# A change to a kernel

A Trainium2 kernel in raw Bass. Each change is traced through the code before it is run; then its result is given, and at the end why.

## The inputs

From the reference program:

~~~python
D_MODEL = 1024
BATCH = 1
SEQ = 512
DEPTH = 1
GRID_W = 64
D_MIX = D_MODEL
EPS = 1e-6
CONV_W = 256
CONV_K = 3
NA_HEADS = 4
NA_DH = 64
NA_W = NA_HEADS * NA_DH
NA_KH = 8
NA_KW = 16
GDN_HEADS = 4
GDN_DK = 128
GDN_DV = 128
GDN_W = GDN_HEADS * GDN_DV
GDN_CONV_K = 3
GDN_CHUNK = 64
GDN_QKV = 2 * GDN_HEADS * GDN_DK + GDN_W
IN_SPLITS = (CONV_W, CONV_W, CONV_W, NA_W, NA_W, NA_W, GDN_QKV, GDN_W, 2 * GDN_HEADS, 2 * GDN_HEADS)
D_IN = 3 * CONV_W + 3 * NA_W + GDN_QKV + GDN_W + 4 * GDN_HEADS
N_GROUPS = 4
EXPERTS_PER_GROUP = 8
N_EXPERTS = N_GROUPS * EXPERTS_PER_GROUP
TOP_K = 2
D_EXPERT = 512
MOE_BLOCK = 256
CHUNK = 64
GM_BLOCK = 128
GM_GROUP_DIM = 128
GM_WIDTH = D_MODEL
GM_GROUPS = GM_WIDTH // GM_GROUP_DIM
HG_DK = 128
HG_DV = 128
HG_HEADS = D_MODEL // 128
HG_KWIDTH = HG_HEADS * HG_DK
HG_WIDTH = HG_HEADS * HG_DV
HG_CHUNK = 16
D_FF = -((-8 * D_MODEL) // (3 * 256)) * 256
PLE_DIM = 256
ALPHA = (2.0 * DEPTH) ** 0.25
BETA = (8.0 * DEPTH) ** -0.25
def setup_inputs(seed=0):
    out = dict(first_inputs(seed))
    for name, value in second_inputs(seed + 1).items():
        if name != "x":
            out[name + "_2"] = value
    for name, value in third_inputs(seed + 2).items():
        if name != "x":
            out[name + "_3"] = value
    return out
def setup_inputs(seed=0):
    import zlib
    import numpy as np
    out = dict(_drawn_inputs(seed))
    spreads = {}
    factors = {'gdn_norm_w': 2.909,
     'router_group_b': 4.058,
     'router_expert_b': 3.47,
     'post_norm1_3': 8.0,
     'conv_b_3': 2.783,
     'conv_ln_g_3': 2.692,
     'conv_b_out_3': 2.743,
     'lambda_q1_3': 8.0,
     'lambda_k1_3': 6.316,
     'head_norm_3': 3.004,
     'pre_norm2_3': 2.756}
    for name, (base, spread) in spreads.items():
        noise = np.random.default_rng([zlib.crc32(name.encode()), seed]).standard_normal(out[name].shape)
        drawn = base * np.exp(spread * noise) if base else spread * noise
        out[name] = __import__('jax').numpy.asarray(drawn.astype(out[name].dtype))
    for name, factor in factors.items():
        out[name] = (out[name] * factor).astype(out[name].dtype)
    return out
~~~

## The kernel

This version passes the check below. Parts that the changes do not touch are left out, as marked.

~~~python
from collections import namedtuple
from contextlib import ExitStack
import concourse.bass as bass
from concourse import mybir
ALU = mybir.AluOpType
ACT = mybir.ActivationFunctionType
AX_X = mybir.AxisListType.X
F32 = mybir.dt.float32
R = mybir.dt.float32r
I32 = mybir.dt.int32
U32 = mybir.dt.uint32
P = 128
T = 512
TT = T // P
D = 1024
KD = D // P
# ... lines 17 to 19 left out
NA_H, NA_DH, GRID, NA_ROWS = 4, 64, 64, 8
# ... lines 21 to 34 left out
DIFF_H = 8
# ... lines 36 to 58 left out
NORMS = ("n1", "n2", "n3", "ln0", "ln1", "ln2", "pre1", "conv_ln", "post1", "pre2", "post2")
SHIFTED = ("n1", "n2", "ln0", "ln1", "ln2", "pre1", "conv_ln", "pre2")
CENTERED = ("ln0", "ln1", "ln2", "conv_ln")
# ... lines 62 to 109 left out
    def cols(c0, n, step=512):
# ... lines 111 to 191 left out
RING = 4
def build(nc, w, out):
    L, order = plan(w)
    ctx = ExitStack()
    with ctx:
# ... lines 197 to 201 left out
        def signal(name):
            return sem(CHAIN_OF[name][0])
        def seen(name, value):
            chain, base = CHAIN_OF[name]
            return sem(chain), base + value
# ... lines 207 to 227 left out
        ring = overlaid("ring", [P, RING, KD * 512], [1] * RING)
# ... lines 229 to 236 left out
        bank = [ctx.enter_context(nc.psum_tensor(f"bank{i}", [P, 512], F32)) for i in range(8)]
# ... lines 238 to 240 left out
        def sq(name):
            return square[:, SQ[name], :]
# ... lines 243 to 254 left out
        def then(ins, name, n=1):
# ... lines 256 to 260 left out
            def step(ins):
                eng.wait_ge(sem(name), then(ins, name))
# ... lines 263 to 447 left out
        def norm_at(n, what, v):
            shifted = [m for m in NORMS if m in SHIFTED]
            centered = [m for m in NORMS if m in CENTERED]
            rows_ = [m for m in NORMS if m != "n3"]
            among, per = {"squared": (NORMS, KD), "summed": (NORMS, KD), "std": (NORMS, 1), "rstd": (NORMS, 1),
                          "scaled": (rows_, KD), "out": (shifted, KD), "mean": (centered, 1),
                          "centered": (centered, KD)}[what]
            return sem(f"norm_{what}"), among.index(n) * per + v
        def keep_busy(pe, n, b):
            for _ in range(n):
                pe.matmul(bank[b][:], sq("ones"), square[:, 0:4, :].rearrange("p a n -> p (a n)"), start=True, stop=True)
# ... lines 459 to 462 left out
        def norm_sum(pe, n, k, squares):
            pe.wait_ge(*norm_at(n, "squared", k + 1))
# ... lines 465 to 476 left out
        def norm_square(eng, n, k, src, squares):
            if k >= 2:
                eng.wait_ge(*norm_at(n, "summed", k - 1))
# ... lines 480 to 488 left out
        def square_add(dve, n, k, acc):
            dve.wait_ge(*norm_at(n, "squared", k + 1))
# ... lines 491 to 496 left out
        def sum_last(pe, n):
            pe.wait_ge(*norm_at(n, "squared", KD))
# ... lines 499 to 510 left out
        def norm_root(act, n, rstd, e, src=None):
            act.wait_ge(*norm_at(n, "summed", KD))
            act.activation(rstd, bank[4][:] if src is None else src, ACT.Ln, bias=e).then_inc(sem("norm_std"), 1)
            act.wait_ge(*norm_at(n, "std", 1))
            act.activation(rstd, rstd, ACT.Exp, scale=-0.5).then_inc(sem("norm_rstd"), 1)
        def norm_act(act, n, src, squares, rstd, e, shift=None, dst=None, ready=(), func=ACT.Identity,
# ... lines 517 to 521 left out
            for k in range(KD) if not squared else ():
                if n in CENTERED:
                    act.wait_ge(*norm_at(n, "centered", k + 1))
# ... lines 525 to 534 left out
            if n in SHIFTED:
                for k in range(KD):
                    act.wait_ge(*norm_at(n, "scaled", k + 1))
# ... lines 538 to 540 left out
                    act.activation(out, dst(k), func, bias=shift(k)).then_inc(sem("norm_out"), 1)
# ... lines 542 to 545 left out
        def norm_dve(dve, n, src, rstd, gain, dst, xc=None, ready=(), between=None,
# ... lines 547 to 549 left out
            if n in CENTERED:
                dve.wait_ge(*norm_at(n, "mean", 1))
# ... lines 552 to 559 left out
            dve.wait_ge(*norm_at(n, "rstd", 1))
# ... lines 561 to 569 left out
        X = lambda k: x[:, k, :]
        Hn = lambda k: h[:, k, :]
        W = lambda i: A[:, i, :]
        nv = A[:, 10:12, :].rearrange("p a (b n) -> p (a b) n", b=2)
        bias = A[:, 36:44, :].rearrange("p a n -> p (a n)").rearrange("p (h n) -> p h n", h=NA_H)
# ... lines 575 to 607 left out
        def ada_diag(dve, g):
# ... lines 609 to 613 left out
            dve.tensor_reduce(mod_raw[:, j:j + 4], heads(t), AX_X, ALU.add).then_inc(signal("ada_summed_up"), 1)
        def ada_sum(dve, g, cond, step, ks=range(KD)):
# ... lines 616 to 810 left out
        def in_low(dve, k):
            dve.wait_ge(*norm_at("n1", "out", k + 1))
# ... lines 813 to 855 left out
        score_bank = lambda v, s: bank[(4, 1)[v % 2] + s]
# ... lines 857 to 862 left out
        def na_pe(pe):
            def scores(v):
                i, q = na_pairs[v]
                if v >= 2:
                    pe.wait_ge(*seen("na_scored", v - 1))
                for s, r in enumerate(HEADS2):
                    mm = pe.matmul(score_bank(v, s)[:], W(6 + i)[r, q * P:(q + 1) * P], W(8 + i)[r, :],
                                   start=True, stop=True)
                mm.then_inc(signal("na_scores"), 1)
# ... lines 872 to 901 left out
        def na_dve(dve):
# ... lines 903 to 910 left out
            for v, (i, q) in enumerate(na_pairs):
# ... lines 912 to 915 left out
                for s in range(2):
                    ins = dve.scalar_tensor_tensor(na_biased(v)[:, s, :], score_bank(v, s)[:], NA_DH ** -0.5,
                                                   bias[:, 2 * i + s, at:at + T], ALU.mult, ALU.add)
                then(ins, "na_scored")
                dve.wait_ge(*seen("na_scored", v + 1))
                dve.tensor_reduce(max2(v), na_biased(v), AX_X, ALU.max, negate=True).then_inc(signal("na_max"), 1)
# ... lines 922 to 924 left out
        def na_act(act):
# ... lines 926 to 937 left out
            for v in range(len(na_pairs)):
# ... lines 939 to 941 left out
                for s in range(2):
                    ins = act.activation(probs2(v, s), na_biased(v)[:, s, :], ACT.Exp, bias=max2(v)[:, s:s + 1],
                                         accum_out=sum2(v)[:, s:s + 1])
# ... lines 945 to 962 left out
        def scratch(d, i):
# ... lines 964 to 967 left out
            return ring[:, 2 + d, i * T:(i + 1) * T]
# ... lines 969 to 989 left out
        def gdn_norm_act(act):
            act.wait_ge(*seen("y_conv", 2))
            act.preload_act_table_set("natural_log_exp_and_others")
            def log(j):
                act.wait_ge(*seen("l2_summed", j + 1))
                act.activation(W(28 + j), bank[4 + j % 2][:], ACT.Ln, bias=eps).then_inc(sem("l2_logged"), 1)
# ... lines 996 to 1003 left out
            for j in range(2 * GH):
                act.activation(W(28 + j), W(28 + j), ACT.Exp, scale=-0.5).then_inc(signal("l2_std"), 1)
# ... lines 1006 to 1010 left out
        def gdn_softplus_act(act):
# ... lines 1012 to 1017 left out
            step(act.activation(sp, sp, ACT.Exp, scale=-1.0))
            act.activation(sp, sp, ACT.Ln, bias=one).then_inc(signal("gate_softplus"), 1)
            act.activation(tmp[:, 64:72], row("gdn_a_log", 8), ACT.Exp).then_inc(signal("gate_softplus"), 1)
            act.activation(beta, ab[:, :, 8:16], ACT.Sigmoid).then_inc(signal("gate_softplus"), 1)
        def gdn_sums_act(act):
            act.wait_ge(*seen("gate_sums", 1))
            act.activation(small[:, 160:192], bank[4][:, 0:32], ACT.Copy).then_inc(signal("gate_exp"), 1)
            act.activation(tmp[:, 96:160], bank[4][:, 0:64], ACT.Exp).then_inc(signal("gate_exp"), 1)
            act.activation(small[:, 256:320], bank[4][:, 64:128], ACT.Exp).then_inc(signal("gate_exp"), 1)
# ... lines 1027 to 1069 left out
        def gdn_turn_act(act):
            act.wait_ge(*seen("l2_done", 2 * GH))
            for a in range(2):
                ins = act.activation(h[:, 4 * a:4 * a + 4, :].rearrange("p a (g n) -> p (a g) n", n=P), spread(sq("ident"), 16), ACT.Copy, scale=0.0)
# ... lines 1074 to 1147 left out
        def mask_act(act, b, d):
# ... lines 1149 to 1153 left out
            act.activation(W(20 + d), bank[2 + d][:], ACT.Exp).then_inc(signal("row_exp"), 1)
            act.activation(own(W(44 + d)), own(W(44 + d)), ACT.Exp).then_inc(signal("decay"), 1)
# ... lines 1156 to 1323 left out
        out_high = lambda slot: ring[:, 3, (3 + 2 * slot) * T:(5 + 2 * slot) * T]
        MIXED = (0, 1, 2, 3, 12, 13, 14, 15)
        mixed_high = lambda k: ring[:, 2, (3 + k) * T:(4 + k) * T] if k < 4 else Hn(k)
        def scan_act(act):
            for i in range(GN):
                if i == 1:
                    act.wait_ge(*seen("scan_zero", 2))
                for g in range(2):
# ... lines 1332 to 1334 left out
                    for jj in range(2):
                        j = 2 * g + jj
                        ins = act.activation(v_new[:, j * P:(j + 1) * P], bank[g][:, (2 + jj) * P:(3 + jj) * P], ACT.Copy,
                                             scale=beta_step[:, i, j:j + 1])
# ... lines 1339 to 1363 left out
        def gdn_out_act(act):
# ... lines 1365 to 1368 left out
            for j in range(GH):
                act.wait_ge(*seen("gdn_summed", j + 1))
                act.activation(W(20 + j), bank[4 + j][:], ACT.Ln, bias=eps, scale=1.0 / GD)\
                    .then_inc(sem("gdn_logged"), 1)
            act.wait_ge(sem("gdn_logged"), GH)
            for j in range(GH):
                act.activation(W(20 + j), W(20 + j), ACT.Exp, scale=-0.5).then_inc(signal("gdn_std"), 1)
# ... lines 1376 to 1455 left out
        def tokens_pe(pe):
            pe.wait_ge(sem("route_in"), 32)
            for k in range(KD):
                pe.wait_ge(*norm_at("n2", "out", k + 1))
# ... lines 1460 to 1479 left out
            keep_busy(pe, 12, 0)
# ... lines 1481 to 1491 left out
        def tokens_act2(act):
            act.wait_ge(sem("logit_rows"), 1)
            act.activation(logit_rows, bank[5][0:36, :], ACT.Copy).then_inc(sem("logit_rows_here"), 1)
            for i in range(2 * TT):
                if i == 5:
                    act.wait_ge(*seen("route_sub", 1))
                    act.activation(gexp, gexp, ACT.Exp).then_inc(signal("route_exp"), 1)
# ... lines 1499 to 1504 left out
            act.activation(r1, r1, ACT.Exp).then_inc(signal("route_exp"), 1)
        def route_dve(dve):
# ... lines 1507 to 1533 left out
            step(dve.tensor_reduce(gtop, t4(gexp), AX_X, ALU.add))
# ... lines 1535 to 1565 left out
            step(dve.tensor_reduce(rank, e32(prod), AX_X, ALU.add))
# ... lines 1567 to 1569 left out
            step(dve.tensor_reduce(r_order, e32(wide), AX_X, ALU.add))
# ... lines 1571 to 1583 left out
            step(dve.tensor_reduce(n_spill, prod.rearrange("p (e n) -> p e n", n=8), AX_X, ALU.add))
# ... lines 1585 to 1592 left out
            step(dve.tensor_reduce(got, each, AX_X, ALU.add))
# ... lines 1594 to 1599 left out
            step(dve.tensor_reduce(up_to, reach, AX_X, ALU.add))
# ... lines 1601 to 1616 left out
            step(dve.tensor_reduce(rank[:, 0:1], n_pairs, AX_X, ALU.add))
# ... lines 1618 to 1628 left out
            step(dve.tensor_reduce(row0(table_f)[:, 0:32], e32w, AX_X, ALU.add))
            e32s = row0(wide)[:, 0:512].rearrange("p (s n) -> p s n", n=32)
            step(dve.tensor_tensor(e32s, spread(row0(iota)[:, 0:16], 32, at=2), spread(row0(spill_end), 16), ALU.is_ge))
            step(dve.tensor_reduce(row0(table_f)[:, 32:48], e32s, AX_X, ALU.add))
            step(dve.tensor_scalar(row0(table_f), row0(table_f), float(N_EXP - 1), None, ALU.min))
            dve.tensor_copy(table_i, row0(table_f)).then_inc(sem("route_table"), 1)
        moe_w = lambda s, i: (ring[:, i, :] if s == 0 and i < 3 else
                              ring[:, 3, :] if i == 0 else
# ... lines 1637 to 1696 left out
        def moe_pe(pe):
# ... lines 1698 to 1715 left out
            def into(i, j, shares, weights=moe_w, loaded=None):
# ... lines 1717 to 1721 left out
                for k in range(KD):
                    for s, own_ in shares:
                        mm = pe.matmul(bank[4 + j][own_, :], rows_t[:, k * P + own_.start:k * P + own_.stop],
                                       weights(s, j)[:, k * T:(k + 1) * T], start=(k == 0), stop=(k == KD - 1))
                mm.then_inc(sem(("moe_gated", "moe_upped")[j]), 1)
            def down(i, shares):
# ... lines 1728 to 1737 left out
                for h_ in range(2):
                    for f in range(4):
                        for s, own_ in shares:
                            mm = pe.matmul(bank[h_][own_, :], hid_t[:, f * P + own_.start:f * P + own_.stop],
                                           wt[s][:, f, h_ * T:(h_ + 1) * T], start=(f == 0), stop=(f == 3))
                mm.then_inc(sem("moe_downed"), 1)
            keep_busy(pe, 6, 0)
# ... lines 1745 to 1764 left out
        def moe_dve(dve):
# ... lines 1766 to 1781 left out
            def outward(i):
# ... lines 1783 to 1788 left out
                for c in range(2):
                    s = slice(c * T, (c + 1) * T)
# ... lines 1791 to 1809 left out
        def moe_act(act):
            n = pairs(act)
            act.sem_inc(sem("moe_rows_t"), 1)
            def rows_copy(i):
                act.wait_ge(sem("moe_rows_turned"), i + 2)
                for c in range(2):
                    ins = act.activation(rows_t[:, c * T:(c + 1) * T], bank[2 + c][:], ACT.Copy)
# ... lines 1817 to 1821 left out
            def out(i):
                act.wait_ge(sem("moe_downed"), i)
                act.wait_ge(sem("moe_now"), i)
                for c in range(2):
                    ins = act.activation(parts(moe_y_hi[:, c * T:(c + 1) * T]), bank[c][:], ACT.Copy, scale=slot_now[:, 1:2])
# ... lines 1827 to 1845 left out
        def sum_apart(pe, n, squares, out):
            for k in range(KD):
                pe.wait_ge(*norm_at(n, "squared", k + 1))
# ... lines 1849 to 1854 left out
        def n3_ln0_act(act):
            act.preload_act_table_set("natural_log_exp_and_others")
            for k in range(KD):
                act.wait_ge(*norm_at("ln0", "centered", k + 1))
# ... lines 1859 to 1883 left out
        def block1_pe(pe):
# ... lines 1885 to 1899 left out
            keep_busy(pe, 5, 4)
# ... lines 1901 to 1941 left out
        def block1_dve(dve):
# ... lines 1943 to 1959 left out
            norm_dve(dve, "n1", X, n1_r, lambda k: mod[:, 8 + k:9 + k], Hn, between=modulation,
# ... lines 1961 to 2003 left out
        def block2_loads(act):
            act.wait_ge(*norm_at("n3", "squared", 1))
# ... lines 2006 to 2120 left out
        def gmlp_act(act):
# ... lines 2122 to 2128 left out
            for j, tile in enumerate(tiles_of(*L["u2"])):
                split_high(act, gm_slices[10 + j], gm_high)
                b = read_tile(act, tile, j == 0)
                act.activation(W(8 + j), b[:], ACT.Gelu_apprx_tanh, bias=col("b_in_2", j)).then_inc(sem("tile_read"), 1)
                if j == 2:
                    act.wait_ge(*seen("v_moments", TT))
                    act.activation(v_rstd, moments[:, :, 1], ACT.Sqrt, bias=ln_eps).then_inc(signal("v_std"), 1)
# ... lines 2136 to 2142 left out
            for j, tile in enumerate(tiles_of(*L["ga2"])):
# ... lines 2144 to 2148 left out
                act.activation(W(42 + j % 2), b[:], ACT.Sigmoid, bias=col("b_in_2", 48 + j))\
# ... lines 2150 to 2157 left out
        def hg_own(j, i):
            return ring[:, L["i2"][j % 2].slot, i * T:(i + 1) * T]
# ... lines 2160 to 2162 left out
        hg_levels = lambda j: ring[:, L["i2"][j % 2].slot, 2 * T:5 * T]
# ... lines 2164 to 2176 left out
        def lb_act(act):
            act.wait_ge(*seen("lb_diff", 2))
            act.activation(lb, small[:, 152:160], ACT.Sigmoid).then_inc(signal("lb"), 1)
            act.activation(one_less_lb, small[:, 152:160], ACT.Sigmoid, scale=-1.0).then_inc(signal("lb"), 1)
# ... lines 2181 to 2217 left out
        def exps_within(act, j):
            act.wait_ge(*seen("hg_b", 2 * j + 1))
            act.activation(hg_q0(j), hg_b16(j), ACT.Exp).then_inc(signal("hg_exp"), 1)
            act.activation(hg_k0(j), hg_b16(j), ACT.Exp, scale=-1.0).then_inc(signal("hg_exp"), 1)
            act.wait_ge(*seen("hg_b", 2 * j + 2))
            act.activation(hg_start(j), hg_b128(j), ACT.Exp).then_inc(signal("hg_exp"), 1)
            act.activation(decays[:, 4 * j:4 * j + 4], hg_b128(j).rearrange("p (a n) -> p a n", n=P)[:, :, P - 1],
                           ACT.Exp).then_inc(signal("hg_exp"), 1)
        def exps_between(act, j):
            act.wait_ge(*seen("hg_d", 2 * j + 1))
            act.activation(hg_levels(j), hg_levels(j), ACT.Exp).then_inc(signal("hg_exp"), 1)
            act.wait_ge(*seen("hg_d", 2 * j + 2))
            act.activation(hg_end(j), hg_end(j), ACT.Exp).then_inc(signal("hg_exp"), 1)
        def hg_in_act(act):
# ... lines 2232 to 2234 left out
            for j, tile in enumerate(tiles_of(*L["f2"])):
                split_high(act, fqi_slices[j + 2], fqi_high)
                b = read_tile(act, tile)
                act.activation(W(8 + j), b[:], ACT.Sigmoid, bias=neg_bf[:, j:j + 1], scale=-1.0)
                act.activation(W(16 + j), b[:], ACT.Sigmoid, bias=col("b_in_2", 24 + j)).then_inc(sem("tile_read"), 1)
# ... lines 2240 to 2242 left out
            for j, tile in enumerate(tiles_of(*L["q2"])):
                split_high(act, fqi_slices[10 + j], fqi_high)
                b = read_tile(act, tile)
                act.activation(W(24 + j), b[:], ACT.Silu, bias=col("b_in_2", 16 + j)).then_inc(sem("tile_read"), 1)
# ... lines 2247 to 2288 left out
        def in_pairs(pe, g, m, rhs, between, first=None):
# ... lines 2290 to 2292 left out
            for i in range(4):
# ... lines 2294 to 2300 left out
                between(i)
# ... lines 2302 to 2308 left out
        def hg_pe(pe):
            project_split(pe, fq_slices, fqi_high, X, Hn, first=lambda k: pe.wait_ge(*seen("x0_moved", k + 1)))
            project_tokens_split(pe, i_slices, fqi_high, X, Hn, lambda k: None)
            def scores(j):
                pe.wait_ge(*seen("hg_qk", j + 1))
                for b in range(TT):
                    c = slice(b * P, (b + 1) * P)
                    pe.matmul(bank[4][:, c], hg_k0(j)[:, c], hg_q0(j)[:, c], start=True, stop=True)
                for i, span in enumerate(SPANS):
                    for at in range(0, T, span):
                        mid, r = at + span // 2, at % P
                        mm = pe.matmul(bank[4][r:r + span // 2, mid:at + span], hg_level(j, i)[:, at:mid],
                                       hg_level(j, i)[:, mid:at + span], start=True, stop=True)
                mm.then_inc(signal("hg_scored"), 1)
# ... lines 2323 to 2342 left out
            def head_of(j):
                def between(i):
                    if i == 1:
                        scores(j)
# ... lines 2347 to 2349 left out
                return between
            def sums_of(m):
                def between(i):
# ... lines 2353 to 2358 left out
                return between
# ... lines 2360 to 2435 left out
        def hg_act(act):
# ... lines 2437 to 2439 left out
            for j, tile in enumerate(tiles_of(*L["g2"])):
# ... lines 2441 to 2451 left out
                act.activation(h[:, j, :], b[:], ACT.Identity, bias=col("b_in_2", 40 + j)).then_inc(sem("tile_read"), 1)
            out_copy(HH - 1)
            def log(j):
                act.wait_ge(*seen("hg_summed", j + 1))
                act.activation(hg_r(j), bank[4 + j % 2][:], ACT.Ln, bias=eps, scale=1.0 / P).then_inc(sem("hg_logged"), 1)
# ... lines 2457 to 2466 left out
            for j in range(HH):
                act.activation(hg_r(j), hg_r(j), ACT.Exp, scale=-0.5).then_inc(signal("hg_std"), 1)
# ... lines 2469 to 2471 left out
            for j, tile in enumerate(tiles_of(*L["gb2"])):
                b = read_tile(act, tile)
                act.activation(W(16 + j), b[:], ACT.Sigmoid, bias=col("b_in_2", 56 + j)).then_inc(sem("tile_read"), 1)
# ... lines 2475 to 2518 left out
        def shift0_step(pe, k):
            if k == 0:
                pe.wait_ge(*norm_at("ln1", "std", 1))
# ... lines 2522 to 2543 left out
        def ffn2_pe(pe):
            ffn2_early_pe(pe)
            project_begin(pe, ffn_next, ffn_next_high, Hn, x_low, lambda k: shift0_step(pe, k) or norm_at("ln1", "out", k + 1),
# ... lines 2547 to 2570 left out
        def ffn2_act(act):
            for j, tile in enumerate(tiles_of(*L["pg2"])):
                if j < 2:
# ... lines 2574 to 2576 left out
                    act.activation(W(22 + j), W(22 + j), ACT.Sigmoid, bias=gate_bias[:, j:j + 1])\
                        .then_inc(sem("gate_rooted"), 1)
                else:
# ... lines 2580 to 2582 left out
                    act.activation(W(22 + j), b[:], ACT.Sigmoid, bias=col("b_ple_gate_2", j)).then_inc(sem("tile_read"), 1)
                act.wait_ge(*seen("x1_split", j + 1))
                act.activation(X(j), X(j), ACT.Identity, bias=col("ln1_b_2", j)).then_inc(sem("x1_shifted"), 1)
# ... lines 2586 to 2604 left out
            for j, s in enumerate(down_slices):
# ... lines 2606 to 2612 left out
                if j == 3:
                    act.wait_ge(*seen("lam_sums", 1))
                    act.activation(lam_sum, lam_sum, ACT.Exp).then_inc(signal("lam_exp"), 1)
# ... lines 2616 to 2690 left out
        def block2_act(act):
# ... lines 2692 to 2706 left out
            for k in range(KD):
                act.wait_ge(*norm_at("ln1", "centered", k + 1))
                act.activation(parts(u0_high(k)), X(k), ACT.Copy, scale=col("ln1_g_2", k)).then_inc(sem("u0_high"), 1)
# ... lines 2710 to 2719 left out
            def u1_ahead(k):
                if k == 0:
                    act.wait_ge(sem("ln2_mod"), 1)
                act.activation(parts(u1_high(k)), X(k), ACT.Identity, scale=mod[:, 8 + k:9 + k],
                               bias=ln2_mod[:, k:k + 1]).then_inc(sem("u1_high"), 1)
# ... lines 2725 to 2727 left out
        def block2_dve(dve):
            lb_dve(dve)
            step = ordered(dve, "ln0_dve")
            for i in range(4):
                dve.wait_ge(*norm_at("n3", "squared", 2 * i + 2))
# ... lines 2733 to 2735 left out
            def variance():
                dve.wait_ge(*norm_at("n3", "rstd", 1))
# ... lines 2738 to 2740 left out
                dve.wait_ge(*norm_at("ln0", "summed", KD))
                dve.tensor_tensor(W(46), bank[4][:], square3, ALU.mult).then_inc(sem("norm_var"), 1)
            def x0_split(k):
                dve.wait_ge(*norm_at("ln0", "out", k + 1))
                dve.scalar_tensor_tensor(parts(x0_low(k)), X(k), col("ln0_b_2", k), parts(x0_high(k)), ALU.add,
                                         ALU.subtract).then_inc(signal("x0_split"), 1)
            norm_dve(dve, "ln0", X, W(46), lambda k: col("ln0_g_2", k), X, xc=X,
                     ready=(norm_at("n3", "squared", KD),), centre=centre, between=variance,
# ... lines 2749 to 2752 left out
            def x1_low(k):
                dve.wait_ge(*norm_at("ln1", "out", k + 1))
# ... lines 2755 to 2761 left out
            norm_dve(dve, "ln1", X, ln1_rstd, lambda k: col("ln1_g_2", k), X, xc=X, between=u0_lows, also=x1_low)
# ... lines 2763 to 2770 left out
            def pre1_square(k):
                dve.wait_ge(*norm_at("ln2", "out", k + 1))
                norm_square(dve, "pre1", k, X(k), TMP)
            norm_dve(dve, "ln2", X, W(46), lambda k: col("ln2_g_2", k), X, xc=X, between=in3_first, also=pre1_square)
# ... lines 2775 to 2780 left out
        scaled_head = small[:, 116:117]
        d_max = lambda u: small[:, 128 + 2 * (u % 4):130 + 2 * (u % 4)]
        d_sum = lambda u: small[:, 136 + 2 * (u % 4):138 + 2 * (u % 4)]
# ... lines 2784 to 2790 stand in the diff
        SCALE3 = 64 ** -0.5
        dunits = [(q, i) for q in range(TT) for i in range(DIFF_H)]
        rope_tiles = tiles_of(*L["q3"], *L["k3"])
        def lam_dve(dve):
            step = ordered(dve, "lam_dve")
            for i in range(2):
                t = W(44)[:, 0:64]
                step(dve.tensor_tensor(t, row(f"lambda_q{i + 1}_3", 64), row(f"lambda_k{i + 1}_3", 64), ALU.mult))
                ins = dve.tensor_reduce(lam_sum[:, i:i + 1], t, AX_X, ALU.add)
# ... lines 2800 to 2814 left out
        in3_high = lambda slot: ring[:, 2, 2 * T * slot:2 * T * (slot + 1)]
# ... lines 2816 to 2823 left out
        in3_x_high = lambda k: ring[:, 3, k * T:(k + 1) * T]
        conv_sq, conv_r = (lambda i: ring[:, 2, (4 + i) * T:(5 + i) * T]), ring[:, 2, 6 * T:7 * T]
        co_slices, wo3_slices = tile_slices(*L["co3"]), tile_slices(*L["wo3"])
        coo_slices = co_slices + wo3_slices
        for i, s in enumerate(coo_slices):
            s.before = coo_slices[i - 2] if i >= 2 else None
        coo_high = lambda slot: ring[:, 2, 2 * T * slot:2 * T * (slot + 1)]
        conv_high = lambda k: ring[:, 3, k * T:(k + 1) * T]
        L["ff1"][0].also = ("tile_ready", L["co3"][-1].first_tile + 4)
        L["ff1"][3].also = ("tile_ready", L["wo3"][-1].first_tile + 4)
        def shift1_step(pe, k):
            if k == 0:
                pe.wait_ge(*norm_at("pre1", "std", 1))
            shift_products(pe, "shift1", k, in3_early, in3_high, shift1)
        def in3_early_pe(pe):
            keep_busy(pe, 4, 7)
# ... lines 2840 to 2859 left out
        def in3_pe(pe):
            project_begin(pe, in3_next, in3_next_high, in3_x_high, Hn, lambda k: shift1_step(pe, k) or norm_at("pre1", "out", k + 1),
# ... lines 2862 to 2871 left out
            for n, s in enumerate(q_slices + k_slices):
                project_split(pe, [s], in3_high, in3_x_high, Hn,
                              between=(lambda n=n: rotate(n - 1)) if n else None)
# ... lines 2875 to 2878 left out
                if c == 0:
                    pe.wait_ge(*seen("roped", 2 * KD))
                pe.wait_ge(*seen("u_conved", c + 1))
                norm_mean(pe, c, lambda k: W(16 + k))
# ... lines 2883 to 2888 stand in the diff
            project_split(pe, cg_slices, in3_high, in3_x_high, Hn, among=conv_sums)
        CONV_MEAN_AT = ((0, 3), (0, 6), (1, 3), (1, 6), (2, 3), (2, 6), (4, 4), (6, 2))
        def in3_act(act):
            def split_next(n):
                if n + 2 < len(in3_slices):
                    split_high(act, in3_slices[n + 2], in3_high)
            for i in range(2):
                for m, tile in enumerate(tiles_of(*L[f"ub3{i}"])):
                    gate = W(glu_gate[4 * i + m])
                    if i == 0 and m < 2:
# ... lines 2899 to 2901 left out
                        act.activation(gate, gate, ACT.Sigmoid, bias=shift1_out[:, m:m + 1]).then_inc(sem("glu_rooted"), 1)
# ... lines 2903 to 2931 left out
                act.wait_ge(*seen("u_conved", j + 1))
                act.activation(W(j), b[:], ACT.Sigmoid).then_inc(sem("tile_read"), 1)
            for j in range(6):
# ... lines 2935 to 2944 stand in the diff
            ua_tiles = tiles_of(*L["ua30"], *L["ua31"])
            done = [0]
            def conv(n):
                for at in range(done[0], min(done[0] + n, TAPS)):
# ... lines 2949 to 2954 left out
                    else:
                        ins = dve.scalar_tensor_tensor(y[:, i:T], u[:, 0:T - i], tap, y[:, i:T], ALU.mult, ALU.add)
# ... lines 2957 to 2995 left out
            for n in range(32, len(in3_slices)):
                split_next(n)
                conv(6)
# ... lines 2999 to 3005 stand in the diff
        assert sum(CO_COUNT) == 4 * KD
        EARLY, LATE = slice(0, (TT - 1) * P), slice((TT - 1) * P, T)
        COLS3 = [(slice(0, 4), EARLY), (slice(4, 6), EARLY), (slice(6, 7), EARLY), (slice(7, 8), EARLY),
                 (slice(0, 4), LATE), (slice(4, 8), LATE)]
        MERGED3_AT = [3 * DIFF_H + 3, 3 * DIFF_H + 4, 3 * DIFF_H + 5]
        assert CO_UNIT[3] < MERGED3_AT[0] and CO_UNIT[5] < MERGED3_AT[1] and CO_UNIT[6] < MERGED3_AT[2]
# ... lines 3012 to 3029 stand in the diff
                if u:
                    pe.wait_ge(*seen("diff_probs_t", u))
                for k in range(q + 1):
                    mm = pe.transpose(head(bank[0][:], k), head(probs(u, 0), k), sq("ident"))
                mm.then_inc(signal("diff_turned"), 1)
# ... lines 3035 to 3048 left out
            def mix(u):
                q, i = dunits[u]
# ... lines 3051 to 3059 left out
            def back(q):
                pe.wait_ge(*seen("diff_rows", q + 1))
                if q < TT - 1:
                    pe.wait_ge(*seen("diff_squared", DIFF_H * (q + 1) + 1))
                for i in range(2):
                    for k in range(4):
# ... lines 3066 to 3074 stand in the diff
                if CO_PIECES[u]:
                    co_piece(CO_PIECES[u][0])
                turn(u)
                if CO_PIECES[u][1:]:
# ... lines 3079 to 3085 left out
                    mix(u - 1)
            mix(len(dunits) - 1)
            back(TT - 1)
        def merged_high(act, n):
# ... lines 3090 to 3105 stand in the diff
                if u >= 2:
                    act.wait_ge(*seen("diff_mixed", u - 1))
                act.activation(probs_t(u)[:, 0:n], bank[0][:, 0:n], ACT.Copy).then_inc(signal("diff_probs_t"), 1)
            def rows_of(u):
                q, i = dunits[u]
# ... lines 3111 to 3115 left out
                act.activation(att_rows(q)[:, i * P:(i + 1) * P], o, ACT.Copy, scale=r)
                act.activation(bank[2 + u % 2][:, P:2 * P], o, ACT.Square, scale=r, accum_out=d_square(q)[:, i:i + 1])\
                    .then_inc(signal("diff_squared"), 1)
                if i == DIFF_H - 1:
                    act.wait_ge(*seen("diff_squared", u + 1))
                    act.activation(d_square(q), d_square(q), ACT.Ln, bias=eps, scale=1.0 / P)\
                        .then_inc(sem("diff_logged"), 1)
                    act.wait_ge(sem("diff_logged"), q + 1)
# ... lines 3124 to 3138 stand in the diff
                        split_high(act, coo_slices[j + 2], coo_high)
                if u - 1 in MERGED3_AT:
                    merged_high(act, MERGED3_AT.index(u - 1))
            u = len(dunits)
# ... lines 3143 to 3145 left out
        def diff_dve(dve):
# ... lines 3147 to 3152 left out
                dve.wait_ge(*seen("att", (24, 24, 24, 24, 28, 32)[n]))
                dve.wait_ge(sem("tile_read"), L["co3"][0].first_tile + (4, 6, 7, 8, 8, 8)[n])
                dve.tensor_tensor(branch(n), branch(n), attended(n), ALU.add).then_inc(sem("merged3"), 1)
            def merged_low(n):
# ... lines 3157 to 3175 stand in the diff
                step(dve.reciprocal(d_rec(u), d_sum(u)))
                step(dve.scalar_tensor_tensor(d_mix(u), d_sum(u)[:, 0:1], neg_lam, d_rec(u)[:, 1:2], ALU.mult,
                                              ALU.mult))
                dve.scalar_tensor_tensor(probs(u, 0)[:, 0:n], probs(u, 1)[:, 0:n], d_mix(u), probs(u, 0)[:, 0:n],
# ... lines 3180 to 3184 left out
            def to_gates(q, ks=range(KD)):
                c = slice(q * P, (q + 1) * P)
                for k in ks:
                    if k % 4 == 0:
                        dve.wait_ge(*seen("diff_back", 2 * q + k // 4 + 1))
# ... lines 3190 to 3206 stand in the diff
                        co_read(j)
                    if u == CO_UNIT[j] + 2:
                        split_low(dve, coo_slices[j + 2], coo_high)
# ... lines 3210 to 3213 left out
            combine(len(dunits) - 1)
# ... lines 3215 to 3222 left out
            split_low(dve, coo_slices[9], coo_high)
# ... lines 3224 to 3245 left out
        def out3_pe(pe):
# ... lines 3247 to 3251 left out
            project_begin(pe, ff1_next, ff1_next_high, lambda k: W(32 + k), Hn, lambda k: shift3_step(pe, k) or norm_at("pre2", "out", k + 1),
# ... lines 3253 to 3293 left out
        def shift3_step(pe, k):
            if k == 0:
                pe.wait_ge(*norm_at("pre2", "std", 1))
            shift_products(pe, "shift3", k, ff1_early, ff1_high, shift3)
            x_turn_pe(pe, k)
        def ff1_early_pe(pe):
            keep_busy(pe, 4, 7)
# ... lines 3301 to 3331 left out
        def out3_act(act):
            for n in range(3, 6):
                merged_high(act, n)
            split_high(act, coo_slices[9], coo_high)
            for j, tile in enumerate(tiles_of(*L["wo3"])):
                if j + 10 < len(coo_slices):
                    split_high(act, coo_slices[j + 10], coo_high)
# ... lines 3339 to 3349 left out
            for k in range(KD):
                act.wait_ge(*seen("x_att", k + 1))
                act.activation(parts(u3_high(k)), X(k), ACT.Copy, scale=mod[:, 32 + k:33 + k]).then_inc(sem("u3_high"), 1)
# ... lines 3353 to 3384 left out
            act.activation(f_rstd, f_mean, ACT.Ln, bias=eps).then_inc(sem("f_logged"), 1)
            act.wait_ge(sem("f_logged"), 1)
            act.activation(f_rstd, f_rstd, ACT.Exp, scale=-0.5).then_inc(sem("f_rstd"), 1)
        def out3_dve(dve):
            step = ordered(dve, "out3_dve")
            for i, s in enumerate(coo_slices[10:]):
# ... lines 3391 to 3403 left out
            def x_att(k):
                dve.wait_ge(*norm_at("post1", "scaled", k + 1))
# ... lines 3406 to 3411 left out
            def h3_low(k):
                dve.wait_ge(*norm_at("pre2", "out", k + 1))
# ... lines 3414 to 3416 left out
            norm_dve(dve, "pre2", X, W(46), lambda k: mod[:, 32 + k:33 + k], Hn, between=u3_lows, also=h3_low)
# ... lines 3418 to 3437 left out
            for j in range(2, len(ff2_slices)):
                split_low(dve, ff2_slices[j], ff1_high, ff2_rhs(j), deep_rhs_high, deep_rhs_low)
                if j == DEEP3 + 3:
                    for k in range(4):
                        dve.wait_ge(*norm_at("post2", "squared", k + 1))
# ... lines 3443 to 3454 left out
            dve.tensor_reduce(f_mean, bank[4][:, 0:TT * KD].rearrange("p (t k) -> p t k", k=KD)[:, :, 3:KD], AX_X,
# ... lines 3456 to 3475 left out
        def block3_dve(dve):
# ... lines 3477 to 3484 left out
            def h3_low(k):
                dve.wait_ge(*norm_at("pre1", "out", k + 1))
                dve.scalar_tensor_tensor(parts(Hn(k)), Hn(k), mod[:, k:k + 1], parts(in3_x_high(k)), ALU.add,
                                         ALU.subtract).then_inc(signal("h3_in_split"), 1)
            norm_dve(dve, "pre1", X, W(46), lambda k: mod[:, 8 + k:9 + k], Hn, between=u1_lows, also=h3_low)
# ... lines 3490 to 3524 left out
def squares():
# ... lines 3526 to 3536 left out
    m = {
# ... lines 3538 to 3542 left out
        "rope_rot": rot, "causal_add": np.where(c > s, -BIG, 0.0), "half_lo": (s < 64) & (c >= 0),
# ... lines 3544 to 3557 left out
def rope_tables():
# ... lines 3559 to 3561 left out
    ang = (np.arange(T, dtype=np.float32)[None, :] * np.tile(inv, 4)[:, None]).astype(np.float32)
    keep = np.broadcast_to((np.arange(T) % HC != 0).astype(np.float32), (P, T))
# ... lines 3564 to 3574 left out
def lay_out(inputs):
# ... lines 3576 to 3580 left out
    arrays["x"] = np.ascontiguousarray(np.asarray(inputs["x"])[0].T.reshape(KD, P, T).transpose(1, 0, 2))
    arrays["na_bias"] = na_bias(np.asarray(inputs["na_rpb"])[0])
    arrays["vectors"] = np.ascontiguousarray(
        np.concatenate([np.asarray(inputs[n]).reshape(-1, P) for n, _ in VECTORS]).T)
# ... lines 3585 to 3591 left out
def kernel(**inputs):
# ... lines 3593 to 3598 left out
    out = nc.dram_tensor("out_x", (1, T, D), F32, kind="ExternalOutput").ap()
# ... lines 3600 to 3602 left out
~~~

## The check

Each version is built for the chip and then run in the instruction-level simulator with its race detector on. The run must end, and the outputs must be finite and agree with the reference within bounds. A version can fail by a data race, a semaphore race, a deadlock, NaN or inf, wrong values, a read of memory that it has not written, or a refusal by the build. The simulator fills memory that was never written with NaN and refuses most reads of bytes that still belong to an earlier tile. The race detector takes semaphore waits and drains, with what follows from them, as order. Queue order serves between TensorE's matmuls and transposes, except in the row-tile case below; on another engine it does not order a compute instruction's write after an earlier compute instruction's read, whatever the distance. It also counts as data races, when nothing orders them, two engines on one PSUM bank and 32-partition quadrant, reads included; two matmuls from different row tiles of one tiling mode into one bank and quadrant; and two Pool instructions in which different Q7 cores both read or both write the same 16 partitions, the cores being counted from each operand's start partition. A wait on an engine's compute instruction covers its earlier compute instructions. Most reads of SBUF or PSUM bytes last written under another tensor's name are refused, padding included.

## Change 1, to the kernel above

~~~diff
--- before.py
+++ after.py
@@ -2784,7 +2784,10 @@
         d_rec = lambda u: small[:, 144 + 2 * (u % 4):146 + 2 * (u % 4)]
         d_mix = lambda u: small[:, 152 + u % 4:153 + u % 4]
         d_square = lambda q: small[:, 160 + 8 * (q % 2):168 + 8 * (q % 2)]
-        probs = lambda u, i: h[:, 2 * (u % 2) + i, :]
+        AHEAD = 2
+        probs = lambda u, i: h[:, 2 * (u % 2) + i, :] if u >= AHEAD else \
+            ring[:, 2, 7 * T + (2 * u + i) * P:7 * T + (2 * u + i + 1) * P]
+        score_bank = lambda u, j: bank[4 + 2 * ((u + 1) % 2) + j]
         probs_t = lambda u: h[:, 4 + u % 2, :]
         att_rows = lambda q: ring[:, 2, 4 * T:6 * T] if q % 2 else h[:, 6:8, :].rearrange("p a n -> p (a n)")
         v3_tok = lambda t: A[:, 40 + 2 * t:42 + 2 * t, :].rearrange("p a n -> p (a n)")
@@ -2883,6 +2886,12 @@
             def conv_sums(i, k):
                 if (i, k) in CONV_MEAN_AT:
                     conv_mean(CONV_MEAN_AT.index((i, k)))
+                if i == KD - 1 and k == 0:
+                    diff_scores(pe, 0)
+                if i == KD - 1 and k == 5:
+                    pe.wait_ge(*norm_at("conv_ln", "centered", KD))
+                    pe.wait_ge(*norm_at("conv_ln", "std", 1))
+                    diff_scores(pe, 1)
                 if i == KD - 1 and k < 4:
                     norm_sum(pe, "conv_ln", 2 * k, conv_sq)
                     norm_sum(pe, "conv_ln", 2 * k + 1, conv_sq)
@@ -2935,10 +2944,45 @@
                 split_next(48 + j)
                 cg_read(j)
             def last_two():
+                for u in range(AHEAD):
+                    diff_exps(act, u)
                 cg_read(6)
                 cg_read(7)
             norm_act(act, "conv_ln", lambda k: W(16 + k), conv_sq, conv_r, eps,
                      shift=lambda k: col("conv_ln_b_3", k), dst=lambda k: W(16 + k), func=ACT.Silu, begin=last_two)
+        def diff_scores(pe, u):
+            q, i = dunits[u]
+            n = P * (q + 1)
+            if u >= 2:
+                pe.wait_ge(*seen("diff_exp", 2 * (u - 1)))
+            for j in range(2):
+                r = 64 * ((i + j) % 2)
+                mm = pe.matmul(score_bank(u, j)[:, 0:n], W(24 + 4 * j + i // 2)[r:r + 64, q * P:q * P + P],
+                               W(32 + 4 * j + i // 2)[r:r + 64, 0:n], start=True, stop=True)
+            mm.then_inc(signal("diff_scores"), 1)
+        def diff_exps(act, u):
+            q, i = dunits[u]
+            n = P * (q + 1)
+            act.wait_ge(*seen("diff_max", u + 1))
+            if u >= AHEAD + 2:
+                act.wait_ge(*seen("diff_turned", u - 1))
+            for j in range(2):
+                act.activation(probs(u, j)[:, 0:n], score_bank(u, j)[:, 0:n], ACT.Exp,
+                               bias=d_max(u)[:, j:j + 1], scale=SCALE3, accum_out=d_sum(u)[:, j:j + 1])\
+                    .then_inc(signal("diff_exp"), 1)
+        def diff_maxes(dve, step, u):
+            q, i = dunits[u]
+            n = P * (q + 1)
+            dve.wait_ge(*seen("diff_scores", u + 1))
+            for j in range(2):
+                d = score_bank(u, j)[:, n - P:n]
+                ins = dve.tensor_tensor(d, d, sq("causal_add"), ALU.add)
+            step(ins)
+            for j in range(2):
+                ins = dve.tensor_reduce(d_max(u)[:, j:j + 1], score_bank(u, j)[:, 0:n], AX_X, ALU.max,
+                                        negate=True)
+            step(ins)
+            dve.tensor_scalar(d_max(u), d_max(u), SCALE3, None, ALU.mult).then_inc(signal("diff_max"), 1)
         TAPS = KD * CONV3
         def in3_dve(dve):
             step = ordered(dve, "in3_dve")
@@ -2999,7 +3043,8 @@
             conv(TAPS)
             dve.wait_ge(*seen("u_conved", KD))
             norm_dve(dve, "conv_ln", lambda k: W(16 + k), conv_r, lambda k: col("conv_ln_g_3", k),
-                     lambda k: W(16 + k), xc=lambda k: W(16 + k))
+                     lambda k: W(16 + k), xc=lambda k: W(16 + k),
+                     between=lambda: [diff_maxes(dve, step, u) for u in range(AHEAD)])
         CO_COUNT = [0 if u < 3 else 2 if 5 <= u <= 7 else 1 for u in range(len(dunits))]
         CO_PIECES = [range(sum(CO_COUNT[:u]), sum(CO_COUNT[:u + 1])) for u in range(len(dunits))]
         CO_UNIT = [next(u for u, ps in enumerate(CO_PIECES) if 4 * j + 3 in ps) for j in range(KD)]
@@ -3012,18 +3057,7 @@
         branch = lambda n: A[:, 0:8, :][:, COLS3[n][0], COLS3[n][1]]
         attended = lambda n: A[:, 8:16, :][:, COLS3[n][0], COLS3[n][1]]
         def diff_pe(pe):
-            pe.wait_ge(*norm_at("conv_ln", "std", 1))
-            pe.wait_ge(*norm_at("conv_ln", "centered", KD))
-            def scores(u):
-                q, i = dunits[u]
-                n = P * (q + 1)
-                if u >= 2:
-                    pe.wait_ge(*seen("diff_exp", 2 * (u - 1)))
-                for j in range(2):
-                    r = 64 * ((i + j) % 2)
-                    mm = pe.matmul(bank[4 + 2 * (u % 2) + j][:, 0:n], W(24 + 4 * j + i // 2)[r:r + 64, q * P:q * P + P],
-                                   W(32 + 4 * j + i // 2)[r:r + 64, 0:n], start=True, stop=True)
-                mm.then_inc(signal("diff_scores"), 1)
+            scores = lambda u: diff_scores(pe, u)
             def turn(u):
                 q, i = dunits[u]
                 pe.wait_ge(*seen("diff_probs", u + 1))
@@ -3066,9 +3100,8 @@
                         mm = pe.transpose(head(bank[2 + i][:], k),
                                           att_rows(q)[:, (4 * i + k) * P:(4 * i + k + 1) * P], sq("ident"))
                     mm.then_inc(signal("diff_back"), 1)
-            scores(0)
-            scores(1)
             pe.wait_ge(sem("tile_read"), L["cg3"][-1].first_tile + 4)
+            keep_busy(pe, 4, 3)
             for u in range(len(dunits)):
                 if u + 2 < len(dunits):
                     scores(u + 2)
@@ -3090,16 +3123,6 @@
             act.wait_ge(sem("merged3"), n + 1)
             high_of(act, attended(n), branch(n)).then_inc(sem("merged3_high"), 1)
         def diff_act(act):
-            def exps(u):
-                q, i = dunits[u]
-                n = P * (q + 1)
-                act.wait_ge(*seen("diff_max", u + 1))
-                if u >= 2:
-                    act.wait_ge(*seen("diff_turned", u - 1))
-                for j in range(2):
-                    act.activation(probs(u, j)[:, 0:n], bank[4 + 2 * (u % 2) + j][:, 0:n], ACT.Exp,
-                                   bias=d_max(u)[:, j:j + 1], scale=SCALE3, accum_out=d_sum(u)[:, j:j + 1])\
-                        .then_inc(signal("diff_exp"), 1)
             def copy_t(u):
                 n = P * (dunits[u][0] + 1)
                 act.wait_ge(*seen("diff_turned", u + 1))
@@ -3124,15 +3147,16 @@
                     act.activation(d_square(q), d_square(q), ACT.Exp, scale=-0.5).then_inc(signal("diff_std"), 1)
             act.preload_act_table_set("natural_log_exp_and_others")
             for u in range(len(dunits)):
-                exps(u)
+                if u >= AHEAD:
+                    diff_exps(act, u)
                 if u:
                     copy_t(u - 1)
                 if u >= 2:
                     rows_of(u - 2)
-                for k in range(2 * u, min(2 * u + 2, KD)):
+                for k in range(2 * (u - 1), min(2 * u, KD)) if u else ():
                     act.wait_ge(*norm_at("conv_ln", "out", k + 1))
                     high_of(act, conv_high(k), W(16 + k)).then_inc(sem("conv_high"), 1)
-                for s in coo_slices[:2] if u == 1 else ():
+                for s in coo_slices[:2] if u == 2 else ():
                     split_high(act, s, coo_high)
                 for j in range(KD):
                     if u == CO_UNIT[j] + 1:
@@ -3157,19 +3181,6 @@
                 dve.wait_ge(sem("merged3_high"), n + 1)
                 dve.tensor_tensor(parts(branch(n)), branch(n), parts(attended(n)), ALU.subtract)\
                     .then_inc(sem("merged3_split"), 1)
-            def maxes(u):
-                q, i = dunits[u]
-                n = P * (q + 1)
-                dve.wait_ge(*seen("diff_scores", u + 1))
-                for j in range(2):
-                    d = bank[4 + 2 * (u % 2) + j][:, n - P:n]
-                    ins = dve.tensor_tensor(d, d, sq("causal_add"), ALU.add)
-                step(ins)
-                for j in range(2):
-                    ins = dve.tensor_reduce(d_max(u)[:, j:j + 1], bank[4 + 2 * (u % 2) + j][:, 0:n], AX_X, ALU.max,
-                                            negate=True)
-                step(ins)
-                dve.tensor_scalar(d_max(u), d_max(u), SCALE3, None, ALU.mult).then_inc(signal("diff_max"), 1)
             def combine(u):
                 n = P * (dunits[u][0] + 1)
                 dve.wait_ge(*seen("diff_exp", 2 * (u + 1)))
@@ -3190,17 +3201,18 @@
                     dve.scalar_tensor_tensor(W(8 + k)[:, c], head(bank[2 + k // 4][:], k % 4), scaled_head,
                                              W(8 + k)[:, c], ALU.mult, ALU.mult).then_inc(signal("att"), 1)
             for u in range(len(dunits)):
-                maxes(u)
+                if u >= AHEAD:
+                    diff_maxes(dve, step, u)
                 if u:
                     combine(u - 1)
                 if u % DIFF_H == 2 and u > 2:
                     norm_rows(u // DIFF_H - 1)
                 if u % DIFF_H == 3 and u > 3:
                     to_gates(u // DIFF_H - 1)
-                for k in range(2 * (u - 1), min(2 * u, KD)) if u else ():
+                for k in range(2 * (u - 2), min(2 * (u - 1), KD)) if u > 1 else ():
                     dve.wait_ge(sem("conv_high"), k + 1)
                     low_of(dve, W(16 + k), conv_high(k)).then_inc(sem("conv_split"), 1)
-                for s in coo_slices[:2] if u == 2 else ():
+                for s in coo_slices[:2] if u == 3 else ():
                     split_low(dve, s, coo_high)
                 for j in range(KD):
                     if u == CO_UNIT[j] + 1:
~~~

### Trace

1. The diff, hunk by hunk.
   - 2784: adds `AHEAD = 2`, sends `probs` for u<2 to `ring[:, 2, 7T..8T]`, and adds `score_bank`.
   - 2883: `diff_scores` for units 0 and 1 is issued inside cg3 tile 7 (PE).
   - 2935: `last_two` gains two `diff_exps`. `diff_scores`, `diff_exps` and `diff_maxes` move up to build level, with banks from `score_bank`.
   - 2999: `norm_dve` for conv_ln gets `between=` with two `diff_maxes`.
   - 3012 and 3066: `diff_pe` loses its std and centered waits and scores 0 and 1, and gains `keep_busy(pe, 4, 3)`.
   - 3090 and 3124: act skips exps 0 and 1; conv_high and the first coo high splits come one unit later.
   - 3157 and 3190: the same for DVE.

2. `probs` for u<2. Offsets are 7T+(2u+i)·128 for u,i in 0..1, so 7T to 8T of a slot 8T wide (`KD * 512`). Neighbours are `conv_sq` at 4T–6T, `conv_r` at 6T–7T and `att_rows` odd at 4T–6T. Units 0 and 1 have q=0, so n=128, exactly one view. The first write comes after `diff_max`, which comes after `diff_scores` on PE. Does unit 2 in `h[:, 0:2]` need the dropped `diff_turned` wait? Unit 0 is no longer in h, so only cg3's reads of `Hn` matter, and `cg_read(7)` precedes unit 2 on act. Unit 4 reuses unit 2's h and waits `diff_turned` 3, which is unit 2's turn. Closed.

3. `score_bank` values: u=0 gives 4+2·1+j, banks 6 and 7; u=1 gives 4 and 5; u=2 gives 6 and 7; u=31 gives 4 and 5. Norm sums sit in bank 4 (`bank[4][:] if src is None`). Scores 1 into banks 4 and 5 wait `centered` KD and `std` 1, so the Ln read of bank 4 is complete. Reuse at u≥2 waits `diff_exp` 2(u−1), both exps of unit u−2. Row offsets: j=0 of u=0 has r=0 and j=1 has r=64, in separate banks. The diff phase is consistent with itself.

4. Can PE at tile 7, k=5 wait for ever on std? Std needs `norm_sum` of all eight squares; these are issued at k=0..3, before k=5. DVE's centering comes before `between`: ln0's own `between=variance` waits `summed`, which needs squares, which need centering. On act, `begin` must come after the squares, since the passing `cg_read(7)` needs tile 7, whose sums wait on squares. Whether `begin` comes before or after `norm_root` is in left-out lines. If before, `diff_exps` 1 would wait on scores 1, which waits on std. Undecided on the printed lines. The Ln, Exp, Exp, Sigmoid order looks like a deliberate `begin` after the root.

5. `keep_busy(pe, 4, 3)` writes bank 3 after `tile_read` reaches the last cg3 tile. Later PE writes to bank 3 (mix, back) follow in queue order. Closed for cg3.

6. The later conv split: act does k=0,1 at u=1 and k=6,7 at u=4; DVE does k=0,1 at u=2 and k=6,7 at u=5. `CO_COUNT` starts pieces at u=3 (1), u=4 (1), u=5 (2). Piece 0 at PE u=3 can need DVE's u=3 split of slice 0, which needs act u=2, which needs `copy_t(1)` (PE turn 1) and `rows_of(0)` (mix 0 at PE u=1). If the pieces go two k each, piece 3 at u=5 needs DVE u=5, whose `combine(4)` needs act's unit 4 exps and its wait on unit 2's turn. All are before PE u=5. No cycle appears.

7. `diff_maxes` takes `step` from its caller, `ordered(dve, "in3_dve")` for units 0 and 1. Each of its two groups is ended by a wait before its result is used. Each tensor_tensor has one PSUM input (`d`) and one from `square`, which respects the Trainium skill's PSUM page limit of one PSUM tensor input. Closed.

8. New names against old ones. `diff_scores`, `diff_exps` and `diff_maxes` replace locals. `score_bank` is different, since the kernel already has, at the same eight-space level of `build`,
   `score_bank = lambda v, s: bank[(4, 1)[v % 2] + s]`
   used in `na_pe` (`pe.matmul(score_bank(v, s)[:], ...)`) and `na_dve` (`scalar_tensor_tensor(na_biased(v)[:, s, :], score_bank(v, s)[:], ...)`). Does each use keep its own definition? Both names are the one local variable of `build`. `na_pe` and `na_dve` are closures and look it up when called. `block1_pe` and `block1_dve` are themselves only definitions, and block definitions run on to `block3_dve` at 3475, below the new assignment. The calls at the end are left out, but functions such as `in3_act` already use names bound later (`diff_*` now, and `CONV_MEAN_AT` after `conv_sums`), so the file is laid out for emission after all definitions. The neighbourhood attention then gets the diff's map.

9. Effect on the attention. Old: v=0 in banks 4 and 5, v=1 in 1 and 2, v=2 in 4 and 5. New: v=0 in 6 and 7, v=1 in 4 and 5, v=2 in 6 and 7. The writer and the reader move together, so values do not go astray by a mismatch, and v≥2 still waits `na_scored` v−1, whose reads are of unit v−2. The question is who else holds 6 and 7 at that time. Scores need four banks, and the old map takes 1, 2, 4, 5 rather than the plain 4 to 7. This leaves 0, 3, 6 and 7 for turned probabilities, mixed outputs and whatever runs beside them. Two heads of 128×512 turned probabilities fill two banks, and 6 and 7 are the only adjacent pair outside the old score set.

10. If 6 and 7 hold turned or mixed results, then DVE reads scores in bank 6 or 7 while PE writes the next turn there. The Trainium skill's PSUM page says any two engines on one bank and 32-partition quadrant collide, and that the hardware does not arbitrate. No wait ties the two uses, since the waits were written for disjoint banks. Lines 857–862 and 872–901, which would name the other banks, are left out, so the occupancy is inferred from the odd choice of (4, 1).

11. Weighing. Moving the diff units is ordered on the printed lines, with the place of `begin` as a lesser doubt (a hang). The rebinding of `score_bank` is certain in Python terms if emission follows the definitions, and it moves block 1's scores into banks the old map avoided. Block 1 runs long before the diff phase, so it would be met first. The forecast is a PSUM data race in the neighbourhood attention, with overwritten values as the next likeliest form.

Verdict before the run: it fails with a data race (chance of passing: 15 in 100).

### Result

The version failed with a data race.

~~~text
PsumBankConflict: PSUM bank conflict (core 0): PE WRITE(bank6) and the earlier DVE READ(bank6) both use PSUM bank 6, partitions 0-31, and nothing orders them: the earlier instruction is DVE instruction #251 and engine PE is only synchronized with DVE instructions through #250.
Prior Instruction I-16708 : DVE TensorScalarPtr wait:S[scalar_a]>=13 out=[dt.float32@A_set+14336:[[24576, 128], [1, 512]]] in=[dt.float32@bank6_set:[[512, 128], [1, 512]], 0.125, dt.float32@A_set+18624:[[24576, 128], [1, 512]]] op0=AluOpType.mult reverse0=False op1=AluOpType.add reverse1=False apply_transpose=False is_tensor_scalar_addr=False is_scalar_tensor_tensor=True is_tensor_tensor_scan=False negate_second_output=False 
Current Instruction I-1473 :  PE Matmult wait:S[vector_c]>=1 out=[dt.float32@bank6_set:[[512, 128], [1, 128]]] in=[dt.float32@square_set:[[2432, 128], [1, 128]], dt.float32@A_set+16384:[[24576, 128], [1, 128]]] start_tensor_calc=True stop_tensor_calc=True is_transpose=True tile_size=(128, 128) tile_position=(0, 0) 
~~~

## Trying a fix

Steps 8 to 10 found it: the late `score_bank` sends `na_dve`'s read, DVE instruction #251 with scale 0.125, to bank6, where PE transpose I-1473 writes, synchronized only through #250. The diff phase needs its own name, so that `na_pe` and `na_dve` regain theirs.

~~~diff
--- before.py
+++ after.py
@@ -2788,5 +2788,5 @@
         probs = lambda u, i: h[:, 2 * (u % 2) + i, :] if u >= AHEAD else \
             ring[:, 2, 7 * T + (2 * u + i) * P:7 * T + (2 * u + i + 1) * P]
-        score_bank = lambda u, j: bank[4 + 2 * ((u + 1) % 2) + j]
+        diff_score_bank = lambda u, j: bank[4 + 2 * ((u + 1) % 2) + j]
         probs_t = lambda u: h[:, 4 + u % 2, :]
         att_rows = lambda q: ring[:, 2, 4 * T:6 * T] if q % 2 else h[:, 6:8, :].rearrange("p a n -> p (a n)")
@@ -2958,5 +2958,5 @@
             for j in range(2):
                 r = 64 * ((i + j) % 2)
-                mm = pe.matmul(score_bank(u, j)[:, 0:n], W(24 + 4 * j + i // 2)[r:r + 64, q * P:q * P + P],
+                mm = pe.matmul(diff_score_bank(u, j)[:, 0:n], W(24 + 4 * j + i // 2)[r:r + 64, q * P:q * P + P],
                                W(32 + 4 * j + i // 2)[r:r + 64, 0:n], start=True, stop=True)
             mm.then_inc(signal("diff_scores"), 1)
@@ -2968,5 +2968,5 @@
                 act.wait_ge(*seen("diff_turned", u - 1))
             for j in range(2):
-                act.activation(probs(u, j)[:, 0:n], score_bank(u, j)[:, 0:n], ACT.Exp,
+                act.activation(probs(u, j)[:, 0:n], diff_score_bank(u, j)[:, 0:n], ACT.Exp,
                                bias=d_max(u)[:, j:j + 1], scale=SCALE3, accum_out=d_sum(u)[:, j:j + 1])\
                     .then_inc(signal("diff_exp"), 1)
@@ -2976,9 +2976,9 @@
             dve.wait_ge(*seen("diff_scores", u + 1))
             for j in range(2):
-                d = score_bank(u, j)[:, n - P:n]
+                d = diff_score_bank(u, j)[:, n - P:n]
                 ins = dve.tensor_tensor(d, d, sq("causal_add"), ALU.add)
             step(ins)
             for j in range(2):
-                ins = dve.tensor_reduce(d_max(u)[:, j:j + 1], score_bank(u, j)[:, 0:n], AX_X, ALU.max,
+                ins = dve.tensor_reduce(d_max(u)[:, j:j + 1], diff_score_bank(u, j)[:, 0:n], AX_X, ALU.max,
                                         negate=True)
             step(ins)
~~~

With `diff_score_bank` in the definition and its four uses, the neighbourhood attention returns to banks 4, 5, 1 and 2, and the diff units keep the change's map. No wait or count moves. The remaining risk is a later fault that this one hid: the place of `begin` in `norm_act`, the earlier holders of banks 6 and 7, or of `ring[:, 2, 7T..8T]`, all resting on left-out lines. The printed order around them looks consistent, so a pass is likelier. Chance of passing: 80 in 100.

The patched version passed the check.

The run confirms that the name was the fault: with `diff_score_bank` the race is gone and no other shows, though the patched version was not run on a chip. The patch cures the fault, adds no wait and gives up no part of the change. The risks that the forecast names, `begin` and the earlier holders of banks 6 and 7 and of `ring[:, 2, 7T..8T]`, did not appear in the simulator. No other printed place needs mending.

## Why change 1 failed

Two rules decide the case. A name bound twice in one Python function is one variable, and a closure reads whatever it holds when called. The Trainium skill's PSUM page forbids two engines in one bank and quadrant at once. Bank 6 was no score bank in the old map, which is what protected the transpose; its own line is not printed. That page says such a collision raises an error and spoils data unarbitrated, so results on a chip could be wrong if the two overlap.

The trace in hindsight. Step 8 decided it; it only misplaces `block3_dve`, which stands at line 3476, not 3475. Step 9's map recounts correctly. Steps 8, 9 and 10 rested on inference: step 8 on emission following the definitions, since the calls are left out, and steps 9 and 10 on the occupancy of banks 6 and 7. The result settles the first, and the occupancy for bank 6; for bank 7 nothing is shown. Step 4's doubt, where `begin` stands relative to the root, is settled for the simulator as far as a hang goes: the patched version keeps that order and passes.

To carry over. When a change adds a name to one long Python function full of closures, search that function for any other binding of the name, earlier or later. Where there is one, give the new thing its own name, or work out again what each closure called after the later binding will read.
